# A change to a kernel

A Trainium2 kernel in raw Bass. Each change is traced through the code before it is run; then its result is given, and at the end why.

## The inputs

From the reference program:

~~~python
D_MODEL = 1024
BATCH = 1
SEQ = 128
DEPTH = 2
DEC_BATCH = 1
DEC_SEQ = 512
PAST_LEN = 128
GRID_W = 64
N_DIR = 2
N_ADA = 6
RMS_EPS = 1e-6
N_A_LAYERS = (DEPTH + 1) // 2
N_B_LAYERS = DEPTH // 2
A_HEADS = 8
A_DK = D_MODEL // 16
A_DV = D_MODEL // A_HEADS
A_CHUNK = 64
A_QK = A_HEADS * A_DK
A_V = A_HEADS * A_DV
A_COLS = 2 * A_QK + 2 * A_V + 2 * N_DIR * A_HEADS
B_HEAD_DIM = 64
B_HEADS = D_MODEL // B_HEAD_DIM
B_LORA_W = 64
B_LORA_A = 64
B_LORA_G = 128
B_DECAY_SCALE = 0.606531
B_LN_EPS = 64e-5
D_FF = 128 * ((8 * D_MODEL // 3 + 127) // 128)
N_EXPERTS = 8
TOP_K = 2
D_FF_EXPERT = D_FF // 2
kernel_name = 'bidir_mlstm_rwkv7_prefix_diffusion_step'
~~~

The reference program's inputs, by name, type and shape:

~~~text
x_prompt: float32 [1, 128, 1024]
x_sample: float32 [1, 512, 1024]
state_mlstm_C: float32 [1, 1, 2, 8, 64, 128]
state_mlstm_n: float32 [1, 1, 2, 8, 64]
state_mlstm_m: float32 [1, 1, 2, 8]
state_rwkv_S: float32 [1, 1, 2, 16, 64, 64]
c: float32 [1, 1024]
c_ctx: float32 [1024]
w_ada: float32 [2, 1024, 6144]
b_ada: float32 [2, 6144]
g_norm1: float32 [2, 1024]
g_norm2: float32 [2, 1024]
w_m_in: float32 [1, 1024, 3104]
b_m_in: float32 [1, 3104]
g_m_head: float32 [1, 1024]
w_m_out: float32 [1, 1024, 1024]
mu_rwkv: float32 [1, 6, 1024]
w_rkv: float32 [1, 3, 1024, 1024]
w_decay0: float32 [1, 2, 1024]
w_decay1: float32 [1, 2, 1024, 64]
w_decay2: float32 [1, 2, 64, 1024]
w_iclr0: float32 [1, 2, 1024]
w_iclr1: float32 [1, 2, 1024, 64]
w_iclr2: float32 [1, 2, 64, 1024]
w_gate1: float32 [1, 1024, 128]
w_gate2: float32 [1, 128, 1024]
k_k: float32 [1, 1024]
k_a: float32 [1, 1024]
r_k: float32 [1, 16, 64]
g_ln_x: float32 [1, 1024]
b_ln_x: float32 [1, 1024]
w_rwkv_out: float32 [1, 1024, 1024]
w_ff_gu: float32 [1, 1024, 5632]
w_ff_down: float32 [1, 2816, 1024]
w_router: float32 [1, 1024, 8]
b_router: float32 [1, 8]
w_exp_gu: float32 [1, 8, 1024, 2816]
w_exp_down: float32 [1, 8, 1408, 1024]
g_final: float32 [1024]
~~~

## The kernel

This version passes the check below. Parts that the changes do not touch are left out, as marked.

~~~python
from contextlib import ExitStack
import numpy as np
import concourse.bass as bass
from concourse import mybir
F32 = mybir.dt.float32
ALU = mybir.AluOpType
ACT = mybir.ActivationFunctionType
AX = mybir.AxisListType
P = 128
D = 1024
KT = D // P
LAT, CTX = 512, 128
# ... lines 13 to 16 left out
AH, DK, DV = 8, 64, 128
CH = TOK // P
BH, HD = 16, 64
# ... lines 20 to 22 left out
DFF = 2816
FT = DFF // P
NE = 8
ET = DFF // 2 // P
IN_TILES = 26
CAP = 192
# ... lines 29 to 34 stand in the diff
_at = 0
for _name, _w in (("ident", 128), ("ones", 128), ("headones", 128), ("headmean", 128), ("center", 128),
# ... lines 37 to 41 left out
VEC = {}
# ... lines 43 to 48 left out
N_VEC = _at
class Steps:
    def __init__(self, sem, names):
        self.sem, self.names, self.at = sem, names, {n: k + 1 for k, n in enumerate(names)}
        assert len(self.at) == len(names)
# ... lines 54 to 58 left out
    def wait(self, eng, name, lap=0):
        eng.wait_ge(self.sem, lap * len(self.names) + self.at[name])
# ... lines 61 to 157 left out
def build(nc, A):
    with ExitStack() as ctx:
# ... lines 160 to 166 left out
        vec = sb("vec", [P, N_VEC])
        wrouter = sb("wrouter", [P, KT, NE])
        scond = sb("scond", [P, KT, 32])
# ... lines 170 to 174 left out
        NA = 34560
        arena = sb("arena", [P, NA])
        PS = ctx.enter_context(nc.psum_tensor("PS", [P, 8, 512], F32))
        psf = PS[:].rearrange("p b n -> p (b n)")
        def cst(name, rows=slice(0, P)):
            a, w = CONST[name]
            return const[rows, a:a + w]
# ... lines 182 to 212 left out
        r.at = vaug_at + ADA_SLOTS * KT * 256 + 2 * 256
# ... lines 214 to 242 left out
        ada_region = arena[:, vaug_at:vaug_at + ADA_SLOTS * KT * 256 + 2 * 256]
# ... lines 244 to 249 stand in the diff
        hid_f = r(FT, TOK)
        sums_at = r.at
        ff_t = [r(KT // 2, HT) for _ in range(3)]
# ... lines 253 to 258 stand in the diff
        S1d, S2d, S4d = (r(FT // 2, P) for _ in range(3))
# ... lines 260 to 264 left out
        MA = r(UNITS, 2, HD)
        kbt_at = r.at
        KBt = r(UNITS, 2, HD)
        la_at = r.at
        LA = r(UNITS, 2, HD)
# ... lines 270 to 272 left out
        QM = r(UNITS, 2, HD)
        St = r(UNITS, HD)
        rkv1 = r(3, TOK)
        split = r.at
# ... lines 277 to 305 left out
        def eyes(i):
            return cst("eye64").unsqueeze(1).unsqueeze(1).to_broadcast([P, 2, len(PAIRS[i][0]), HD])
# ... lines 308 to 314 left out
        assert r.at <= split, (r.at, split)
        rkv_t = blocks(arena[:, r.at:], 3)
        assert r.at + 3 * KT // 2 * HT <= split + 3 * TOK
        r = Region()
        hn2 = r(KT, TOK)
        rout_t, rout_u = blocks(arena[:, 10 * TOK:], 3), rows4(arena[:, 16 * TOK:])
# ... lines 321 to 327 left out
        routed = r.at
# ... lines 329 to 331 left out
        r.at = routed
# ... lines 333 to 336 left out
        xe = r(KT, CAP)
# ... lines 338 to 343 stand in the diff
        slots_in, placed = sem("slots_in"), sem("placed")
# ... lines 345 to 348 left out
        ada_slab_ready = [sem(f"ada_slab_ready{k}") for k in range(ADA_SLOTS)]
        ada_slab1_ready = sem("ada_slab1_ready")
        ada_used, ada_copied, ada_t, ada_done = sem("ada_used"), sem("ada_copied"), sem("ada_t"), sem("ada_done")
# ... lines 352 to 354 left out
        norm_sq, norm_sum, norm_std = sem("norm_sq"), sem("norm_sum"), sem("norm_std")
# ... lines 356 to 373 left out
        mpe, mact, mdve, mpool = (Steps(sem(f"mlstm_{n}"), s) for n, s in zip(("pe", "act", "dve", "pool"), mlstm_steps()))
# ... lines 375 to 390 left out
        zeroed = sem("zeroed")
# ... lines 392 to 409 left out
        base, after = {}, []
        for name, slab_tiles in (("ada", [2] * 48), ("in", [2] * 13), ("mout", [2] * 4), ("ff", [2] * FT), ("ffd", [1] * 8),
                                 ("rkv", [2] * 12), ("lora", [2, 1]), ("rout", [2] * 4), ("moe", [2] * 15 * NE)):
            base[name] = after[-1] if after else 0
# ... lines 414 to 420 stand in the diff
            eng.wait_ge(slab_ready[n % RING], 16 * (n // RING + 1))
# ... lines 422 to 433 left out
        def ffd_slab(n):
            return ring[:, (FFD0 + n) % RING, :].rearrange("p (a kt n) -> p a kt n", a=2, kt=FT // 2)
# ... lines 436 to 439 left out
        def stream(sp, dram, first, count, width):
            n0 = slab_n["sp"]
            def load(k, slot):
                src = dram[k + first] if isinstance(k, int) else dram[bass.ds(k + first, 1)].rearrange("a p n -> p (a n)")
                sp.dma_start(ring[:, slot, 0:width], src).then_inc(slab_ready[slot], 16)
            need = lambda n: after[n - RING] if n >= RING else 0
            k = 0
            while k < count:
                rest = (count - k) // RING
                step = {need(n0 + k + RING * i + u) - need(n0 + k + RING * (i - 1) + u)
                        for i in range(1, rest) for u in range(RING)}
                if rest > 1 and len(step) == 1 and need(n0 + k) > 0:
                    grow = step.pop()
                    with sp.Fori(0, rest) as i:
                        for u in range(RING):
                            sp.wait_ge(tiles_done, i * grow + need(n0 + k + u))
                            load(i * RING + (k + u), (n0 + k + u) % RING)
                    k += rest * RING
                else:
                    if need(n0 + k):
                        sp.wait_ge(tiles_done, need(n0 + k))
                    load(k, (n0 + k) % RING)
                    k += 1
            slab_n["sp"] += count
# ... lines 464 to 473 left out
        def mm_tile(pe, a, w, src, kt_n, last_wait=None, each=None):
            for kt in range(kt_n):
# ... lines 476 to 479 left out
                for lo, hi in HALVES:
                    m = pe.matmul(acc(a)[:, lo:hi], w(kt), src(kt, lo, hi), start=kt == 0, stop=kt == kt_n - 1)
# ... lines 482 to 484 left out
        def _(sp):
            k8 = A["k8"]
            W8 = KT * 256
            def ada_load(g):
# ... lines 489 to 494 stand in the diff
            sp.dma_start(x[:], A["x"]).then_inc(loaded, 16)
# ... lines 496 to 502 left out
            sp.wait_ge(ada_used, 1)
            ada_load(2)
            sp.dma_start(wrouter[:], A["wrouter"]).then_inc(wrouter_in, 16)
            for k in range(IN_SLABS):
                if k + RING < IN_SLABS:
# ... lines 508 to 514 stand in the diff
            mdve.wait(sp, "m11")
            sp.dma_start(A["m_out"][0:32], gf[0:32, TOK - 1:TOK], allow_slow_non_contiguous=True).then_inc(out_done, 16)
# ... lines 517 to 519 left out
            in_dve.wait(sp, "C22", IN_SLABS - 1)
            in_act.wait(sp, "c1", IN_SLABS - 1)
# ... lines 522 to 532 stand in the diff
            stream(sp, k8, 99, 2, W8)
            sp.wait_ge(zero_stored, 16 * 4)
# ... lines 535 to 552 left out
            for j in range(KT):
# ... lines 554 to 556 left out
                else:
                    last_dve.wait(sp, "yg", KT - 2)
                    stream(sp, k8, 101, 1, W8)
# ... lines 560 to 562 left out
                if j + 2 < KT:
                    rkv_load(j + 2)
# ... lines 565 to 571 stand in the diff
                for k in range(per):
                    slot = (n0 + k) % RING
                    sp.wait_ge(tiles_done, e * 30 + after[n0 + k - RING])
                    if k < ET:
                        src = k8[bass.ds(e * ET + (105 + k), 1)].rearrange("a p n -> p (a n)")
                        w = W8
                    else:
                        src = A["exd"][bass.ds(e * 4 + (k - ET), 1)].rearrange("a p n -> p (a n)")
                        w = SLAB
                    sp.dma_start(ring[:, slot, 0:w], src).then_inc(slab_ready[slot], 16)
# ... lines 582 to 586 left out
        def _(pool):
            pool.wait_ge(loaded, 32)
            mpool.done(pool.memset(glow[0:64], 1.0), "ones")
            for d in range(2):
                rows = slice(32 * d, 32 * d + 32)
                heads = cst("ident")[rows, 32 * d:32 * d + AH].unsqueeze(2).to_broadcast([32, AH, 64])
# ... lines 593 to 596 left out
            def one_hot_rows(d):
                rows = cst("ident")[bot, 64 + d * 32:64 + d * 32 + AH]
                return pool.tensor_copy(ng[bot, d], rows.unsqueeze(2).to_broadcast([64, AH, P]))
            def spread(n):
                d, c = MGRP[n]
                pick = cst("ident")[0:64, d * 32:d * 32 + AH].unsqueeze(2).to_broadcast([64, AH, P])
                return pool.tensor_tensor(ng[0:64, d], pick, negG[0:64, c * P:(c + 1) * P].unsqueeze(1).to_broadcast([64, AH, P]), ALU.mult)
            def weigh_k(n):
                d, c = MGRP[n]
                return pool.tensor_tensor(kw[:, n % 2].rearrange("p (h k) -> p h k", h=AH), ktok[:, c].rearrange("p (h k) -> p h k", h=AH),
                                          colw[:, c, 0, d * 32:d * 32 + AH].unsqueeze(2).to_broadcast([P, AH, DK]), ALU.mult)
# ... lines 608 to 614 left out
            mpool.wait(pool, "hot1")
            mdve.wait(pool, "negG")
# ... lines 617 to 623 stand in the diff
            mdve.wait(pool, "cols1")
            mdve.wait(pool, "T14")
            mpool.done(weigh_k(0), "kw0")
            mpool.done(weigh_k(1), "kw1")
            for u in range(NU):
# ... lines 629 to 640 left out
                if hf == 0 and n - 2 in SECOND:
                    mact.wait(pool, f"rs{n - 2}")
                    hh = rows_of_heads(n - 2)
                    mpool.done(pool.tensor_tensor(hh, hh, ms[:, MGRP[n - 2][1]].unsqueeze(2).to_broadcast([P, AH, DV]), ALU.mult), f"hn{n - 2}")
            mdve.wait(pool, f"h{NU - 1}")
# ... lines 646 to 651 stand in the diff
                pool.dma_start(A["rows"].rearrange("(q p a) n -> q p (a n)", p=P, a=3)[q], zeros).then_inc(zero_stored, 16)
            pool.wait_ge(zero_stored, 16 * 4)
            for j in range(KT):
                off = lambda lv, n: cst("off")[:, OFF[lv] * HD:(OFF[lv] + 1) * HD].unsqueeze(1).to_broadcast([P, n, HD])
                off2 = cst("off")[:, 0:HD].unsqueeze(1).unsqueeze(1)
# ... lines 657 to 659 left out
                for i in range(3):
                    gram_dve.wait(pool, f"GB{i}", j)
                    masks.done(pool.tensor_tensor(of_pair(LTm[:, 0], i), of_pair(LA[:, :, 0], i), off2.to_broadcast([P, 2, len(PAIRS[i][0]), HD]), ALU.mult), f"off2{i}")
# ... lines 663 to 676 left out
            with pool.If(1 - dense):
                def rows(k, c):
                    return bass.IndirectOffsetOnAxis(ap=rows_i[:, k * CH + c:k * CH + c + 1].bitcast(mybir.dt.uint32), axis=0)
# ... lines 680 to 689 left out
        def _(pe):
# ... lines 691 to 702 left out
            def ada_group(group, bank):
                slab = ada_slab1 if group == 1 else ada_slab
                for q in range(4):
                    if group == 1:
                        pe.wait_ge(ada_slab1_ready, 64)
                    else:
                        pe.wait_ge(ada_slab_ready[q], 16 * max(group, 1))
                for kt in range(KT):
                    for q in range(4):
                        m = pe.matmul(PS[32 * q:32 * q + 32, bank, 0:256], scond[:, kt, :], slab[q][:, kt, :], start=kt == 0, stop=kt == KT - 1)
                m.then_inc(ada_used, 1)
            def ada_columns(group, bank):
                pe.wait_ge(ada_copied, group + 1)
# ... lines 716 to 721 stand in the diff
            ada_columns(1, 3)
# ... lines 723 to 730 left out
            def one_of_seven(name, k, n, src, tok, sums, each=None):
# ... lines 732 to 739 left out
                rhs = {"P1": src[:, 0:4, LO], "P2": src[:, 4:8, LO], "P3": src[:, 4:8, HI], "P5": tok[0], "P4": tok[2],
                       "P6": tok[1], "P7": src[:, 0:4, HI]}[name]
# ... lines 742 to 753 left out
            def normed(n, name, first):
                at = {"P1": 0, "P2": 4}.get(name)
                if not first or at is None:
                    return None
                return lambda i: pe.wait_ge(norm_done, 16 * n + 2 * (at + i) + 2)
# ... lines 759 to 765 left out
            for k in range(IN_SLABS):
                in_slab(k)
                g = ada_after(k)
                if g:
                    if g > 2:
                        pe.wait_ge(ada_done, g - 1)
# ... lines 772 to 784 stand in the diff
                src = (ws_r, gi)[kind]
                m = pe.transpose(PS[:, 6 + n // 8, (n % 8) * 64:(n % 8) * 64 + 64], src[0:64, c * P:(c + 1) * P],
                                 cst("ident", slice(0, 64))[:, 0:64])
# ... lines 788 to 799 left out
            for n, (c, kind) in enumerate(VK):
                if n >= 4:
                    (mdve if VK[n - 4][1] == "k" else mact).wait(pe, f"T{n - 4}")
                src = {"v0": v_[:, 0:4], "v1": v_[:, 4:8], "k": k_}[kind]
                for t in range(4):
                    m = pe.transpose(PS[:, n % 4, t * P:(t + 1) * P], src[:, t, c * P:(c + 1) * P], cst("ident"))
# ... lines 806 to 873 left out
            for k, n in enumerate(SECOND):
# ... lines 875 to 882 left out
                for h in range(AH):
                    m = pe.transpose(psf[:, (k % 3) * 1024 + h * P:(k % 3) * 1024 + (h + 1) * P], hs_t[:, c, h * DV:(h + 1) * DV], cst("ident"))
                mpe.done(m, f"hT{n}")
            mdve.wait(pe, "mo9")
            for k in range(4):
# ... lines 888 to 894 stand in the diff
                    if k == 0:
# ... lines 896 to 901 stand in the diff
            def ffd_bank_free(p, name):
                i = 7 * p + PRODUCTS.index(name) - 6
                if i < 0:
                    ffg_dve.wait(pe, KEPT_BY[SEVEN[7 + i]], FT - 1)
# ... lines 906 to 909 left out
            for p in range(4):
                w1, w2, first = ffd_slab(2 * p), ffd_slab(2 * p + 1), p == 0
                slab_wait(pe, FFD0 + 2 * p)
                if first:
                    ffg_dve.wait(pe, "h0", FT - 2)
                ffd_bank_free(p, "P1")
                ffd_pe.done(product(ffd_bank(p, "P1"), w1[:, 0], hid_pair[:, :, 0, LO], half_k), "P1")
                if first:
                    ffg_dve.wait(pe, "h0", FT - 1)
# ... lines 919 to 1226 left out
                    ro_pe.done(one_of_seven(name, k, RO0 + k, gk, rout_t, ro_sums), name)
# ... lines 1228 to 1233 stand in the diff
                for lo, hi in HALVES:
                    m = pe.matmul(psf[0:NE, lo:hi], wrouter[:, kt, :], hn2[:, kt, lo:hi], start=kt == 0, stop=kt == KT - 1)
            m.then_inc(logits_rows, 1)
            def token_major(n):
# ... lines 1238 to 1240 left out
                for t in range(4):
                    m = pe.transpose(PS[:, 3 + n % 5, t * P:(t + 1) * P], hn2[:, half * 4 + t, c * P:(c + 1) * P], cst("ident"))
                m.then_inc(hnt_t, 1)
            token_major(0)
            pe.wait_ge(logits_copied, 1)
# ... lines 1246 to 1251 stand in the diff
            oh = one_hot.rearrange("p c e -> p (c e)")
            pe.matmul(PS[:, 0, 0:CH * NE], cst("strict0"), oh, start=True, stop=False)
            for back in range(1, CH):
                pe.matmul(PS[:, 0, back * NE:CH * NE], cst("ones"), oh[:, 0:(CH - back) * NE], start=False, stop=back == CH - 1)
            for c in range(CH):
                m = pe.matmul(PS[:, 1, 0:NE], cst("ones"), one_hot[:, c], start=c == 0, stop=c == CH - 1)
            m.then_inc(counted, 1)
            for n in range(5, 2 * CH):
# ... lines 1260 to 1265 stand in the diff
                    for c in range(CH):
                        m = pe.matmul(PS[:, (1, 2, 6, 7)[i], t * 256:t * 256 + CAP], hnt[:, c, kt * P:(kt + 1) * P], place[:, c],
# ... lines 1268 to 1273 stand in the diff
                pe.wait_ge(hnt_ready, 2 * CH)
                pe.wait_ge(comb_ready, 1)
                for e in range(NE):
                    pe.wait_ge(free["cb"], e + 1)
                    for c in range(CH):
                        m = pe.matmul(acc(e % 3)[:, c * P:(c + 1) * P], comb_w[:, c, e:e + 1].to_broadcast([P, P]), cst("ident"),
# ... lines 1280 to 1317 left out
            with pe.Else():
# ... lines 1319 to 1358 left out
                with pe.Fori(1, NE) as e:
                    pe.wait_ge(xg_in, e * 32 + 32)
                    for i in range(4):
                        if i == 2:
                            pe.wait_ge(yo_dve, e * 2 + 2)
                        for t in range(2):
                            b0 = t * 256
# ... lines 1366 to 1378 left out
                for c in range(CH):
                    pe.wait_ge(combine, 2 * c + 2)
                    for half in range(2):
                        if c > 1:
                            pe.wait_ge(outs_used, 2 * (c - 2) + half + 1)
                        for t in range(4):
                            m = pe.transpose(out_bank(c, half)[:, t], hnt[:, c, (4 * half + t) * P:(4 * half + t + 1) * P], cst("ident"))
# ... lines 1386 to 1390 left out
        def _(act):
            def norm_a(n, buf, done=None, at=0):
                for kt in range(KT):
                    if done:
                        act.wait_ge(done, at + kt + 1)
                    act.activation(buf[:, kt], x[:, kt], ACT.Square).then_inc(norm_sq, 1)
                norm_root(n)
            def norm_root(n):
# ... lines 1399 to 1401 left out
                act.activation(rstd[:], rstd[:], ACT.Exp, scale=-0.5).then_inc(norm_std, 1)
            act.wait_ge(vec_in, 16)
            act.wait_ge(cond_zero, 1)
            act.activation(scond[:, :, 0:2], vcol("cond", 0, 2 * KT).rearrange("p (a b) -> p a b", b=2), ACT.Silu).then_inc(cond_ready, 1)
            act.wait_ge(loaded, 32)
            norm_a(0, hn)
            def copy_rows(group, bank):
                act.wait_ge(ada_used, group + 1)
                if group > 1:
                    act.wait_ge(ada_t, group - 1)
# ... lines 1412 to 1417 stand in the diff
                    for s, (lo, hi) in enumerate(HALVES):
# ... lines 1419 to 1445 left out
            def finish_in(k):
                for n in (2 * k, 2 * k + 1):
                    in_dve.wait(act, "C22" if n % 2 else "C12", k)
                    if n < 18:
                        act.activation(z[:, n], z[:, n], ACT.Copy, scale=DK ** -0.5).then_inc(in_fin, 1)
# ... lines 1451 to 1496 left out
            def residual_laps(n, buf, pe_steps, act_steps, dve_steps, u, tiles):
                for k in range(4):
# ... lines 1499 to 1501 left out
                    act_steps.done(act.activation(u[0], seven_bank(k, "P1"), ACT.Copy), "c1")
# ... lines 1503 to 1507 left out
            norm_root(1)
# ... lines 1509 to 1514 stand in the diff
                if k:
                    ffg_dve.wait(act, "U2", k - 1)
                ffg_act.done(act.activation(ff_u[0], seven_bank(k, "P1"), ACT.Copy), "c1")
# ... lines 1518 to 1521 left out
            for p in range(4):
# ... lines 1523 to 1525 left out
                ffd_act.done(act.activation(c1d, ffd_bank(p, "P1"), ACT.Copy), "c1")
# ... lines 1527 to 1537 left out
            for k in range(12):
# ... lines 1539 to 1541 left out
                rk_act.done(act.activation(rkv_u[0], seven_bank(k, "P1"), ACT.Copy), "c1")
# ... lines 1543 to 1579 left out
            def piece(j, n):
# ... lines 1581 to 1587 left out
                if kind == "V":
                    dst, src = Vt.rearrange("p (k r) n -> p r k n", r=2), PS[:, b:b + 2, 0:5 * HD].rearrange("p r (k n) -> p r k n", k=5)
                elif kind == "KB":
                    dst, src = of_pair(merged(KBt), i), bank_pair(b, i, P)
                else:
                    dst, src = of_pair(QM[:, :, int(kind == "MV")], i), bank_pair(b, i, HD)
# ... lines 1594 to 1622 left out
            for j in range(KT):
# ... lines 1624 to 1645 left out
                for i in range(3):
                    post_pe.wait(act, f"WU{i}", j)
                    post_act.done(act.activation(of_pair(merged(WU), i), bank_pair(2 * i, i, P), ACT.Copy, scale=-1.0), f"WU{i}")
# ... lines 1649 to 1664 left out
                    if nxt and n < len(PIECES):
                        piece(j + 1, n)
# ... lines 1667 to 1672 stand in the diff
            act.wait_ge(exp_in, 1)
            act.activation(e12, e12, ACT.Exp).then_inc(exp_done, 1)
            act.wait_ge(routes_ready, 1)
            dense = act.value_load(rows_i[0:1, 2 * CH:2 * CH + 1], min_val=0, max_val=1)
            with act.If(dense):
                credit(act, free["cb"], 3)
                for e in range(NE):
                    act.wait_ge(cb_full, e + 1)
                    act.activation(cb[:, e], acc(e % 3), ACT.Copy).then_inc(free["cb"], 1)
# ... lines 1682 to 1686 left out
            with act.Else():
                def rows_of(e, lo, hi):
                    if isinstance(e, int):
                        return A["rows"][e * CAP + lo:e * CAP + hi]
                    return A["rows"][bass.ds(e * CAP + lo, hi - lo)]
# ... lines 1692 to 1697 left out
                def expert(e, last):
                    for i in (0, 2):
                        act.wait_ge(xg_t, e * 4 + (i + 1))
                        src = PS[:, (1, 2, 6, 7)[i], :].rearrange("p (t n) -> p t n", t=2)[:, :, 0:CAP]
                        act.activation(xe[:, 2 * i:2 * i + 2], src, ACT.Copy).then_inc(xe_act, 1)
# ... lines 1703 to 1706 left out
                    for f in range(ET):
                        tile_done(act, "moe", e * 30 + (2 * f + 1))
                        act.activation(sge[:, f % 4], PS[:, f % 4, 0:CAP], ACT.Silu).then_inc(gate_done, 1)
                    for o in range(4):
                        tile_done(act, "moe", e * 30 + (2 * ET + 2 * o))
                        act.activation(yf[:, 2 * o], PS[:, 4, 0:CAP], ACT.Copy).then_inc(yf_act, 1)
                    for half in range(2):
# ... lines 1714 to 1716 left out
                        act.activation(yo[:, 0, half * 512:half * 512 + 512], PS[:, 4 + half, :], ACT.Copy).then_inc(yo_act, 1)
# ... lines 1718 to 1725 left out
                def first_row(c):
                    act.wait_ge(gathered[c], 32)
                    act.activation(hnt[:, c], hnt[:, c], ACT.Copy, scale=p1[:, c:c + 1]).then_inc(weighted, 1)
# ... lines 1729 to 1745 left out
        def _(dve):
# ... lines 1747 to 1756 left out
            def norm_v(n, buf):
                dve.wait_ge(norm_std, n + 1)
                for kt in range(KT):
                    dve.tensor_tensor(buf[:, kt], x[:, kt], rstd[:], ALU.mult).then_inc(norm_x, 1)
            dve.memset(scond[:].rearrange("p a b -> p (a b)"), 0.0).then_inc(cond_zero, 1)
# ... lines 1762 to 1861 left out
                    add_square(n, buf, 6)
# ... lines 1863 to 1874 stand in the diff
                link(dve.tensor_scalar(gs[:, la, w], mods[:, la, 3 * w + 1], 1.0, None, ALU.add))
                link(dve.tensor_tensor(gs[:, la, w], gs[:, la, w], g.unsqueeze(2).to_broadcast([P, KT, 2]), ALU.mult))
            for g in range(2):
                ada_columns(g, 2 + g)
            dve.wait_ge(ada_done, 2)
# ... lines 1880 to 1886 left out
            def gated_add(a, t, layer, kind):
                for s, (lo, hi) in enumerate(HALVES):
                    xs = x[:, t, lo:hi] if isinstance(t, int) else x[:, bass.ds(t, 1), lo:hi].rearrange("p a n -> p (a n)")
                    if isinstance(t, int):
                        ga = mods[:, layer, kind, t, s:s + 1]
                    else:
                        ga = mods[:].rearrange("p l k t s -> p (l k t s)")[:, bass.ds(t * 2 + ((layer * NADA + kind) * KT * 2 + s), 1)]
# ... lines 1894 to 1915 left out
            def gate_sums():
# ... lines 1917 to 1922 left out
                mdve.done(dve.tensor_tensor_scan(b_row[Z0], mr[Z0, 0:TOK], gf[Z0], 0.0, ALU.mult, ALU.add), "b0")
# ... lines 1924 to 1927 left out
            def gate_rows():
# ... lines 1929 to 1939 left out
                mp = mprev.unsqueeze(2)
# ... lines 1941 to 1945 left out
                mdve.done(dve.tensor_copy(gend.unsqueeze(2)[Z0], gch[Z0, :, P - 1:P]), "mprev5")
                mdve.done(dve.tensor_copy(gend.unsqueeze(2)[Z1], gch[Z1, :, 0:1]), "gend0")
                mdve.wait(dve, "gend0")
                mdve.done(dve.tensor_tensor(dec[R], mprev[R], gend[R], ALU.add), "gend1")
            in_pair(1, gate_sums)
# ... lines 1951 to 1957 stand in the diff
            cw = colw.rearrange("p c k r -> p (c k r)")
# ... lines 1959 to 1980 left out
            def masked_sum(u):
# ... lines 1982 to 1985 left out
                mdve.done(dve.tensor_tensor(Wt[:, u % 3], PS[:, 0, :].rearrange("p (i n) -> p i n", i=4),
                                            cst(f"neg{d}").unsqueeze(1).to_broadcast([P, 4, P]), ALU.add), f"mask{u}")
# ... lines 1988 to 2043 left out
            mdve.done(dve.tensor_tensor(rows_of_heads(9), rows_of_heads(9), ms[:, MGRP[9][1]].unsqueeze(2).to_broadcast([P, AH, DV]), ALU.mult), "hn9")
# ... lines 2045 to 2076 left out
            for k in range(FT):
# ... lines 2078 to 2081 left out
                if k + 1 < FT:
# ... lines 2083 to 2085 left out
                other_blocks(k, gate_f, hid_f[:, k], ff_u, ffg_pe, ffg_dve)
                for n, part in enumerate((LO, HI)):
# ... lines 2088 to 2093 stand in the diff
                fdt.done(dve.tensor_tensor(T1d[:, a:b], b12, b11, ALU.subtract), f"T1{g}")
                fdt.wait(dve, f"T1{g}")
# ... lines 2096 to 2099 left out
            bank = lambda name: ffd_bank(p, name)
            for p in range(4):
# ... lines 2102 to 2110 left out
                done("C11", add_gated(m1, 0, bank("P2"), 0, 5))
# ... lines 2112 to 2115 left out
                done("U2", dve.tensor_tensor(U2d, bank("P6"), c1d, ALU.add))
# ... lines 2117 to 2119 left out
                done("U3", dve.tensor_tensor(U3d, bank("P7"), U2d, ALU.add))
# ... lines 2121 to 2195 left out
            def log_decay(j, d):
# ... lines 2197 to 2203 left out
                src = T9 if d else T5
# ... lines 2205 to 2247 left out
            def piece(j, n):
# ... lines 2249 to 2254 left out
                src, dst = bank_pair(piece_bank(n), i, P), of_pair(merged(MA if kind == "GK" else LA), i)
# ... lines 2256 to 2282 left out
            for j in range(KT):
# ... lines 2284 to 2302 left out
                for i in range(3):
                    post_pe.wait(dve, f"PR{i}", j)
                    src = bank_pair((6, 0, 6)[i], i, P)
# ... lines 2306 to 2340 left out
            link(dve.tensor_tensor(lg, PS[:, 2, 0:CH * NE].rearrange("p (c e) -> p c e", c=CH),
                                   br.unsqueeze(1).to_broadcast([P, CH, NE]), ALU.add))
            wide_ = lambda a: a.unsqueeze(2).to_broadcast([P, CH, NE])
            def top(src, mx, oh):
                link(dve.tensor_reduce(mx, src, AX.X, ALU.max))
                link(dve.tensor_tensor(eq, src, wide_(mx), ALU.is_equal))
# ... lines 2347 to 2371 left out
            dve.wait_ge(slots_in, 16)
# ... lines 2373 to 2378 stand in the diff
            link(dve.tensor_tensor(p2, e12, p1, ALU.mult))
            dve.wait_ge(routes_ready, 1)
            dense = dve.value_load(rows_i[0:1, 2 * CH:2 * CH + 1], min_val=0, max_val=1)
            with dve.If(dense):
# ... lines 2383 to 2386 left out
                with dve.Fori(0, NE) as e:
                    for f in range(ET):
# ... lines 2389 to 2392 left out
                        dve.tensor_tensor(hid[:, f], hid[:, f], cb[:, bass.ds(e, 1)].rearrange("p a n -> p (a n)"),
# ... lines 2394 to 2400 left out
                dve.wait_ge(norm_std, 5)
# ... lines 2402 to 2407 left out
            with dve.Else():
                dve.sem_inc(pair_used, 1)
                credit(dve, yo_dve, 2)
                with dve.Fori(0, NE) as e:
                    for i in (1, 3):
                        dve.wait_ge(xg_t, e * 4 + (i + 1))
                        src = PS[:, (1, 2, 6, 7)[i], :].rearrange("p (t n) -> p t n", t=2)[:, :, 0:CAP]
                        dve.tensor_copy(xe[:, 2 * i:2 * i + 2], src).then_inc(xe_dve, 1)
                    for f in range(ET):
                        tile_done(dve, "moe", e * 30 + (2 * f + 1))
                        dve.wait_ge(gate_done, e * ET + (f + 1))
                        dve.tensor_tensor(hide[:, f], sge[:, f % 4], PS[:, f % 4, CAP:2 * CAP], ALU.mult).then_inc(pair_used, 1)
# ... lines 2420 to 2465 left out
def constants():
# ... lines 2467 to 2489 left out
    s = np.ones(IN_TILES)
# ... lines 2491 to 2494 left out
    put("code", np.arange(NE, 0, -1))
    return c
def slab8(w):
    n = w.shape[1] // 256
    return w.reshape(KT, P, n, 256).transpose(2, 1, 0, 3).reshape(n, P, KT * 256)
def feat(v):
    return v.reshape(-1, P).T
def layout(i):
    a = {k: np.asarray(v) for k, v in i.items()}
    out = {}
    xs = np.concatenate([a["x_sample"][0], a["x_prompt"][0]])
    out["x"] = np.ascontiguousarray(xs.T.reshape(KT, P, TOK).transpose(1, 0, 2))
    win, bin_ = a["w_m_in"][0], a["b_m_in"][0]
    wi, bi = np.zeros((D, IN_TILES * P), np.float32), np.zeros(IN_TILES * P, np.float32)
    wi[:, 2 * P:], bi[2 * P:] = win[:, :3072], bin_[:3072]
    for kind in range(2):
        for d in range(2):
            src = 3072 + kind * 16 + d * AH
            dst = kind * P + d * 32
            wi[:, dst:dst + AH], bi[dst:dst + AH] = win[:, src:src + AH], bin_[src:src + AH]
    gu = a["w_ff_gu"][0].reshape(D, 2, FT, P).transpose(0, 2, 1, 3).reshape(D, 2 * DFF)
    rkv = a["w_rkv"][0].transpose(1, 0, 2).reshape(D, 12 * 256)
    lo = np.zeros((D, 512), np.float32)
    lo[:, 0:64], lo[:, 64:128] = a["w_decay1"][0, 0], a["w_decay1"][0, 1]
# ... lines 2519 to 2525 stand in the diff
    out["wrouter"] = np.ascontiguousarray(a["w_router"][0].reshape(KT, P, NE).transpose(1, 0, 2))
    l2 = np.stack([a["w_decay2"][0].reshape(P, D), a["w_iclr2"][0].reshape(P, D), a["w_gate2"][0]])
    out["l2"] = np.ascontiguousarray(l2.reshape(3, P, KT, P).transpose(2, 1, 0, 3))
    C0 = np.concatenate([a["state_mlstm_C"][0, 0], a["state_mlstm_n"][0, 0][..., None]], -1)
    out["C0"] = np.ascontiguousarray(C0.reshape(2, 4, 2, DK, DV + 1).transpose(2, 3, 0, 1, 4).reshape(P, 2, 4 * (DV + 1)))
    S = a["state_rwkv_S"][0, 0].reshape(2, KT, 2, HD, HD)
    S0 = np.ascontiguousarray(S.transpose(1, 2, 4, 0, 3).reshape(KT, P, 2, HD))
    out["S0"] = S0
    v = np.zeros((P, N_VEC), np.float32)
    def put(name, val):
        at, w = VEC[name]
        v[:, at:at + w] = val
    put("cond", np.stack([feat(a["c"][0]), feat(a["c_ctx"])], -1).reshape(P, 2 * KT))
# ... lines 2539 to 2544 left out
    at = VEC["m0"][0]
    v[0:AH, at], v[32:32 + AH, at] = a["state_mlstm_m"][0, 0, 0], a["state_mlstm_m"][0, 0, 1]
    out["vec"] = v
    out["const"] = constants()
    out["slots"] = np.ascontiguousarray(np.broadcast_to(np.arange(CAP, dtype=np.float32), (P, CAP)))
    return out
OUTS = {"y": (P, KT, TOK), "C_out": (P, 2, 4 * (DV + 1)), "m_out": (64, 1), "S_out": (KT, P, 2, HD)}
def restore(r):
    y = r["y"].transpose(1, 0, 2).reshape(D, TOK).T
    C = r["C_out"].reshape(2, DK, 2, 4, DV + 1).transpose(2, 3, 0, 1, 4).reshape(2, AH, DK, DV + 1)
    m = r["m_out"][:, 0].reshape(2, 32)[:, :AH]
    S = r["S_out"].reshape(KT, 2, HD, 2, HD).transpose(3, 0, 1, 4, 2)
# ... lines 2557 to 2559 left out
def declare(nc, arrays):
    A = {n: nc.dram_tensor(f"in_{n}", a.shape, F32, kind="ExternalInput").ap() for n, a in arrays.items()}
    A.update({n: nc.dram_tensor(n, s, F32, kind="ExternalOutput").ap() for n, s in OUTS.items()})
    A["rows"] = nc.dram_tensor("expert_rows", (NE * CAP, D), F32, kind="Internal").ap()
    A["rkv_s"] = nc.dram_tensor("rkv_s", (KT, P, 3, TOK), F32, kind="Internal").ap()
# ... lines 2565 to 2573 left out
~~~

## The check

Each version is built for the chip and then run in the instruction-level simulator with its race detector on. The run must end, and the outputs must be finite and agree with the reference within bounds. A version can fail by a data race, a semaphore race, a deadlock, NaN or inf, wrong values, a read of memory that it has not written, or a refusal by the build. The simulator fills memory that was never written with NaN and refuses most reads of bytes that still belong to an earlier tile.

## Change 1, to the kernel above

~~~diff
--- before.py
+++ after.py
@@ -29,6 +29,9 @@
 RING = 3
 ADA_SLOTS = 4
 IN_SLABS = 13
+EARLY = (0, 1, 2, 3, 4, 6, 7, 9, 10)
+LATE = (5, 8, 11)
+GROUPS = EARLY + LATE
 SLAB = 22 * P
 NEG = -1e30
 CONST = {}
@@ -244,6 +247,13 @@
         slab_of = lambda a, k: a[:, k * KT * 256:(k + 1) * KT * 256].rearrange("p (kt n) -> p kt n", kt=KT)
         ada_slab = [slab_of(ada_region, k) for k in range(ADA_SLOTS)]
         ada_slab1 = [slab_of(z[:, 13:26].rearrange("p a b -> p (a b)"), k) for k in range(ADA_SLOTS)]
+        late_at = {9: (25472, 27520, 29568, 31616), 10: (10240, 12288, 14336, 23040), 11: (12288, 14336, 16384, 18432)}
+        SPLIT_KT, split_at = 5, 33664
+        def late_tile(group, q, kt):
+            at = late_at[group][q] + kt * 256
+            if group == 10 and q == 3 and kt >= SPLIT_KT:
+                at = split_at + (kt - SPLIT_KT) * 256
+            return arena[:, at:at + 256]
         ada_rows = ada_region[:, ADA_SLOTS * KT * 256:][:, 0:2 * 256].rearrange("p (g n) -> p g n", g=2)
         r = Region()
         hn_f = r(KT, TOK)
@@ -253,6 +263,9 @@
         ff_u = [r(HT) for _ in range(4)]
         ff_s4 = r(4 * P)
         gate_f = r(TOK)
+        late_rows = {9: hid_f[:, FT - 2, 0:256], 10: hid_f[:, FT - 1, 0:256]}
+        late_bank = {9: PS[:, 7, 256:512], 10: PS[:, 6, 0:256], 11: PS[:, 5, 0:256]}
+        late_turned = {9: PS[:, 7, 0:256], 10: PS[:, 6, 256:512], 11: PS[:, 0, 256:512]}
         hid_pair = hid_f.rearrange("p (i a) n -> p i a n", a=2)
         r.at = sums_at
         T1d, T2d, T4d = (r(FT // 2, HT) for _ in range(3))
@@ -338,6 +351,7 @@
         hide = r(ET, CAP)
         yf = r(KT, CAP)
         sge = r(4, CAP)
+        late_rows[11] = sge.rearrange("p a b -> p (a b)")[:, 0:256]
         slots, place, where0 = r(CAP), r(CH, CAP), r(CH)
         rows_i = sb("rows_i", [P, 2 * CH + 1], mybir.dt.int32)
         vec_in, loaded, wrouter_in = sem("vec_in"), sem("loaded"), sem("wrouter_in")
@@ -414,7 +428,7 @@
             for t in slab_tiles:
                 after.append((after[-1] if after else 0) + t)
         def ada_after(k):
-            return None if k % 6 == 5 or k >= 12 else 2 + k // 6 * 5 + k % 6
+            return None if k % 6 == 5 or k >= 8 else 2 + k // 6 * 5 + k % 6
         IN0, MO0, FF0 = 48, 48 + IN_SLABS, 48 + IN_SLABS + 4
         FFD0, RK0, RO0 = FF0 + FT, FF0 + FT + 8, FF0 + FT + 8 + 12 + 2
         def slab_wait(eng, n):
@@ -489,6 +503,13 @@
                 for q in range(ADA_SLOTS):
                     slab, ready = (ada_slab1[q], ada_slab1_ready) if g == 1 else (ada_slab[q], ada_slab_ready[q])
                     sp.dma_start(slab.rearrange("p kt n -> p (kt n)"), k8[4 * g + q]).then_inc(ready, 16)
+            def late_load(g):
+                for q in range(ADA_SLOTS):
+                    a, whole = late_at[g][q], (g, q) != (10, 3)
+                    n = W8 if whole else SPLIT_KT * 256
+                    sp.dma_start(arena[:, a:a + n], k8[4 * g + q][:, 0:n]).then_inc(ada_slab_ready[q], 16)
+                    if not whole:
+                        sp.dma_start(arena[:, split_at:split_at + W8 - n], k8[4 * g + q][:, n:]).then_inc(ada_slab_ready[q], 16)
             def in_load(k):
                 sp.dma_start(ring[:, k % RING, 0:W8], k8[48 + k]).then_inc(slab_ready[k % RING], 16)
             sp.dma_start(vec[:], A["vec"]).then_inc(vec_in, 16)
@@ -508,7 +529,7 @@
                     tile_done(sp, "in", 2 * k + 1)
                     in_load(k + RING)
                 g = ada_after(k)
-                if g and g + 1 < 12:
+                if g and g + 1 < len(EARLY):
                     sp.wait_ge(ada_used, g + 1)
                     ada_load(g + 1)
             slab_n["sp"] += 48 + 13
@@ -522,11 +543,15 @@
             sp.dma_start(x[:], A["x"]).then_inc(x_back, 16)
             mpe.wait(sp, f"C{NU - 1}")
             mpool.wait(sp, f"add{NU - 1}")
-            stream(sp, k8, 61, 4, W8)
+            stream(sp, k8, 61, 3, W8)
             mdve.wait(sp, f"C{NU - 1}")
             sp.dma_start(A["C_out"], Cst[:, :, 1, :]).then_inc(out_done, 16)
+            mdve.wait(sp, "hn9")
+            late_load(9)
             sp.wait_ge(out_done, 48)
             credit(sp, states_out, 1)
+            late_load(10)
+            stream(sp, k8, 64, 1, W8)
             stream(sp, k8, 65, 22, W8)
             stream(sp, A["ffd"], 0, 8, SLAB)
             stream(sp, k8, 87, 12, W8)
@@ -565,7 +590,9 @@
             sp.wait_ge(st_out, 16 * KT)
             last_dve.wait(sp, "yg", KT - 1)
             sp.dma_start(slots, A["slots"]).then_inc(slots_in, 16)
-            stream(sp, k8, 102, 3, W8)
+            stream(sp, k8, 102, 2, W8)
+            late_load(11)
+            stream(sp, k8, 104, 1, W8)
             with sp.Fori(0, NE) as e:
                 n0 = slab_n["sp"]
                 per = 15
@@ -617,7 +644,7 @@
             mpool.done(spread(0), "ng0")
             mpool.done(spread(1), "ng1")
             mpool.wait(pool, "ng1")
-            pool.wait_ge(ada_used, 12)
+            pool.wait_ge(ada_used, len(EARLY))
             mpool.done(pool.memset(vaug[:, :, :, DV:DV + 1], 1.0), "vones")
             mpe.wait(pool, "T14")
             mpool.done(pool.memset(Cst[:, :, 1, :], 0.0), "czero")
@@ -646,6 +673,7 @@
             mpool.done(add_back(NU - 1), f"add{NU - 1}")
             zeros = arena[:, NA - 3 * D:NA]
             pool.wait_ge(norm_std, 2)
+            pool.wait_ge(ada_used, 11)
             pool.memset(zeros, 0.0).then_inc(zeroed, 1)
             pool.wait_ge(zeroed, 1)
             for q in range(NE * CAP // (3 * P)):
@@ -716,6 +744,18 @@
                 for h in range(2):
                     m = pe.transpose(PS[:, bank, h * P:(h + 1) * P], ada_rows[:, group % 2, h * P:(h + 1) * P], cst("ident"))
                 m.then_inc(ada_t, 1)
+            def late_group(group):
+                for q in range(4):
+                    pe.wait_ge(ada_slab_ready[q], 16 * (group + (q == 3 and group > 9)))
+                for kt in range(KT):
+                    for q in range(4):
+                        m = pe.matmul(late_bank[group][32 * q:32 * q + 32], scond[:, kt, :], late_tile(group, q, kt), start=kt == 0, stop=kt == KT - 1)
+                m.then_inc(ada_used, 1)
+            def late_columns(group):
+                pe.wait_ge(ada_copied, group + 1)
+                for h in range(2):
+                    m = pe.transpose(late_turned[group][:, h * P:(h + 1) * P], late_rows[group][:, h * P:(h + 1) * P], cst("ident"))
+                m.then_inc(ada_t, 1)
             ada_group(0, 0)
             ada_group(1, 1)
             ada_columns(0, 2)
@@ -772,13 +812,13 @@
                         ada_columns(g - 1, 7)
                         pe.wait_ge(ada_copied, g)
                     ada_group(g, 6)
-            pe.wait_ge(ada_done, 11)
-            ada_columns(11, 7)
+            pe.wait_ge(ada_done, len(EARLY) - 1)
+            ada_columns(len(EARLY) - 1, 7)
             slab_n["pe"] += 48 + 13
             in_act.wait(pe, "c1", IN_SLABS - 1)
             in_dve.wait(pe, "C22", IN_SLABS - 1)
             pe.wait_ge(in_fin, 4)
-            pe.wait_ge(ada_done, 12)
+            pe.wait_ge(ada_done, len(EARLY))
             mact.wait(pe, "dec")
             for n in range(10):
                 c, kind = n // 2, n % 2
@@ -888,7 +928,10 @@
                 for name in SEVEN[2:] if k == 0 else SEVEN:
                     mout_product(k, name)
             slab_n["pe"] += 4
+            late_group(9)
             norm(1)
+            pe.wait_ge(norm_std, 2)
+            late_group(10)
             for k in range(FT):
                 for name in SEVEN:
                     bank_free(k, name, ffg_act, ffg_dve, KEPT_BY)
@@ -896,6 +939,9 @@
                         tokens_wait(name, ffg_tok)
                     m = one_of_seven(name, k, FF0 + k, hn_f, ff_t, ffg_sums, normed(1, name, k == 0))
                     ffg_pe.done(m, name)
+                if k == 1:
+                    late_columns(9)
+                    late_columns(10)
             slab_n["pe"] += FT
             half_k = FT // 2
             part_of = lambda i: next(g for g, (a, b) in enumerate(FFD_PARTS) if a <= i < b)
@@ -1228,6 +1274,7 @@
             slab_n["pe"] += 4
             norm(3)
             ro_dve.wait(pe, "m2", 3)
+            late_group(11)
             pe.wait_ge(wrouter_in, 16)
             for kt in range(KT):
                 pe.wait_ge(norm_done, 48 + 2 * kt + 2)
@@ -1246,6 +1293,7 @@
             for c in range(CH):
                 m = pe.transpose(PS[:, 2, c * NE:(c + 1) * NE], logit_rows[0:NE, c * P:(c + 1) * P], cst("ident", slice(0, NE))[:, 0:NE])
             m.then_inc(logits_full, 1)
+            pe.wait_ge(ada_copied, len(GROUPS))
             for n in range(1, 5):
                 token_major(n)
             pe.wait_ge(onehot_ready, 1)
@@ -1260,6 +1308,7 @@
                 token_major(n)
             pe.wait_ge(hnt_ready, 2 * CH)
             pe.wait_ge(placed, 1)
+            late_columns(11)
             for i in range(4):
                 for t in range(2):
                     kt = 2 * i + t
@@ -1268,6 +1317,7 @@
                                       start=c == 0, stop=c == CH - 1)
                 m.then_inc(xg_t, 1)
             n0 = slab_n["pe"]
+            pe.wait_ge(ada_done, len(GROUPS))
             pe.wait_ge(routes_ready, 1)
             dense = pe.value_load(rows_i[0:1, 2 * CH:2 * CH + 1], min_val=0, max_val=1)
             with pe.If(dense):
@@ -1412,6 +1462,9 @@
                 act.activation(ada_rows[:, group % 2], PS[:, bank, 0:256], ACT.Copy).then_inc(ada_copied, 1)
             copy_rows(0, 0)
             copy_rows(1, 1)
+            def copy_late(group):
+                act.wait_ge(ada_used, group + 1)
+                act.activation(late_rows[group], late_bank[group], ACT.Copy).then_inc(ada_copied, 1)
             def norm_b(n, buf, layer, which):
                 for kt in range(KT):
                     act.wait_ge(norm_x, 8 * n + kt + 1)
@@ -1509,6 +1562,8 @@
             act.wait_ge(states_out, 1)
             act.wait_ge(mods_ready, 2)
             norm_b(1, hn_f, 0, 1)
+            copy_late(9)
+            copy_late(10)
             halves = (slice(0, HT), slice(HT, TOK))
             for k in range(FT):
                 ffg_pe.wait(act, "P1", k)
@@ -1667,6 +1722,7 @@
             residual_laps(3, hn2, ro_pe, ro_act, ro_dve, rout_u, rout_tiles)
             norm_root(3)
             norm_b(3, hn2, 1, 1)
+            copy_late(11)
             for n in range(2 * CH):
                 act.wait_ge(hnt_t, n + 1)
                 act.activation(hnt[:, n // 2, (n % 2) * 512:(n % 2) * 512 + 512], PS[:, 3 + n % 5, :], ACT.Copy).then_inc(hnt_ready, 1)
@@ -1863,12 +1919,12 @@
             norm_v(0, hn)
             sums_ahead(IN0, 0, in_pe, in_sums)
             mf = mods[:].rearrange("p l k t s -> p (l k t) s")
-            def ada_columns(group, bank):
+            def ada_columns(group, bank=None):
                 dve.wait_ge(ada_t, group + 1)
-                src = PS[:, bank, 0:256].rearrange("p (h q r) -> p q h r", h=2, q=4)[:, :, :, 0:2]
+                src = (late_turned[group] if bank is None else PS[:, bank, 0:256]).rearrange("p (h q r) -> p q h r", h=2, q=4)[:, :, :, 0:2]
                 b0 = VEC["b_ada"][0]
-                out = mf[:, bass.ds(group * 8, 8), :].rearrange("p (q h) s -> p q h s", h=2)
-                b = vec[:, bass.ds(group * 8 + b0, 8)].rearrange("p (q h) -> p q h", h=2).unsqueeze(3).to_broadcast([P, 4, 2, 2])
+                out = mf[:, bass.ds(GROUPS[group] * 8, 8), :].rearrange("p (q h) s -> p q h s", h=2)
+                b = vec[:, bass.ds(GROUPS[group] * 8 + b0, 8)].rearrange("p (q h) -> p q h", h=2).unsqueeze(3).to_broadcast([P, 4, 2, 2])
                 dve.tensor_tensor(out, src, b, ALU.add).then_inc(ada_done, 1)
             def norm_scale(la, w):
                 g = vcol("gn1" if w == 0 else "gn2", la * KT, KT)
@@ -1951,7 +2007,7 @@
             in_pair(2, gate_rows)
             for k in range(3, IN_SLABS):
                 in_pair(k)
-            ada_columns(11, 7)
+            ada_columns(len(EARLY) - 1, 7)
             mact.wait(dve, "dec")
             mdve.done(dve.tensor_tensor(decx[R], cst("ident")[R, 0:64].unsqueeze(1).to_broadcast([64, CH, 64]),
                                         dec[R].unsqueeze(2).to_broadcast([64, CH, 64]), ALU.mult), "decx")
@@ -2088,6 +2144,10 @@
                     ffg_act.wait(dve, f"sg{n}", k)
                     ffg_dve.wait(dve, f"C2{n + 1}", k)
                     ffg_dve.done(dve.tensor_tensor(hid_f[:, k, part], hid_f[:, k, part], gate_f[:, part], ALU.mult), f"h{n}")
+                if k == 2:
+                    ada_columns(9)
+                    ada_columns(10)
+                    dve.wait_ge(ada_done, 11)
             ffg_dve.wait(dve, "h1", FT - 1)
             for g, (a, b) in enumerate(FFD_PARTS):
                 b11, b12, b21, b22 = (hid_pair[:, a:b, n // 2, (LO, HI)[n % 2]] for n in range(4))
@@ -2373,6 +2433,8 @@
             for c in range(CH):
                 i = dve.tensor_scalar(place[:, c], slots, where0[:, c:c + 1], None, ALU.is_equal)
             i.then_inc(placed, 1)
+            ada_columns(11)
+            dve.wait_ge(ada_done, 12)
             dve.wait_ge(exp_done, 1)
             link(dve.tensor_scalar(p1, e12, 1.0, None, ALU.add))
             link(dve.reciprocal(p1, p1))
@@ -2519,7 +2581,8 @@
     lo[:, 128:192], lo[:, 192:256] = a["w_iclr1"][0, 0], a["w_iclr1"][0, 1]
     lo[:, 256:384] = a["w_gate1"][0]
     eg = a["w_exp_gu"][0].reshape(NE, D, 2, ET, P).transpose(0, 1, 3, 2, 4).reshape(NE, D, 2 * ET * P)
-    out["k8"] = np.concatenate([slab8(a["w_ada"][0]), slab8(a["w_ada"][1]), slab8(wi), slab8(a["w_m_out"][0]), slab8(gu),
+    ada = np.concatenate([slab8(a["w_ada"][0]), slab8(a["w_ada"][1])])
+    out["k8"] = np.concatenate([ada[4 * np.array(GROUPS)[:, None] + np.arange(4)].reshape(48, P, KT * 256), slab8(wi), slab8(a["w_m_out"][0]), slab8(gu),
                                 slab8(rkv), slab8(lo), slab8(a["w_rwkv_out"][0])] + [slab8(eg[e]) for e in range(NE)])
     out["ffd"] = np.ascontiguousarray(a["w_ff_down"][0].reshape(FT // 2, 2, P, 4, 2, P)[:, :, :, :, ::-1].transpose(3, 4, 2, 1, 0, 5).reshape(8, P, SLAB))
     out["exd"] = np.ascontiguousarray(a["w_exp_down"][0].reshape(NE, ET, P, 4, 256).transpose(0, 3, 2, 1, 4).reshape(NE * 4, P, SLAB))
~~~

### Trace

1. The diff, in its order.
- Constants: EARLY (9 groups), LATE (5, 8, 11), GROUPS.
- `late_at`, `late_tile`: arena slots for positions 9, 10 and 11, with tile (10, 3) split at kt 5.
- `late_rows`, `late_bank`, `late_turned`: two hid_f rows and sge; PSUM banks 7, 6, 5 and 0.
- `ada_after`: bound 12 becomes 8.
- SP: `late_load` on `ada_slab_ready[q]`; early loads bounded by 9; mout and rout streams split around the late loads.
- Pool: `ada_used` thresholds of 9, and a new wait for 11 before `zeros`.
- PE: `late_group`, `late_columns`, their calls and waits.
- ACT: `copy_late`. DVE: `ada_columns` with GROUPS, calls at k == 2 and after `placed`.
- Host: `k8` reordered by GROUPS.

2. Early count. `ada_after(k)` gives 2..6 for k = 0..4, None for 5, 7 for k = 6, 8 for k = 7, then None. With groups 0 and 1 that is nine. SP loads g + 1 only while it is below 9, so the last is 8. The tail `ada_columns(8, 7)` runs on PE and DVE, and `ada_done` reaches 9. Pool's wait for 9 is met.

3. Permutation. Each group makes 8 columns of `mf`, one kind of one layer. Positions 9, 10 and 11 are real groups 5, 8 and 11: kind 5 of layer 0, kind 2 of layer 1, kind 5 of layer 1. The host gather `4 * GROUPS + arange(4)` reshapes to 48 slabs, and the output and bias both index `GROUPS[group]`. The scale kinds 1 and 4 of both layers (1, 4, 7, 10) are early. Values line up.

4. Arena. Position 9 covers 25472..33664. Position 10 covers 10240..16384, 23040..24320 and 33664..34432, all below NA = 34560. hn_f is 0..5120, hid_f 5120..19200, ff_t 19200..23040, ff_u 23040..24320, and gate_f ends at 25472. So q3's first 5 * 256 = 1280 columns fit ff_u exactly, and the rest sits behind position 9. `late_rows[9]` is at 17920 and `late_rows[10]` at 18560, outside these slabs. hid_f rows 20 and 21 are rewritten only at k = 20 and 21, after DVE's `ada_done` wait of 11 at k = 2.

5. Does Pool's zero fill run over live slabs? `zeros` starts at 31488 and meets the end of q2 and q3 of position 9 and the split tail of 10. The added `pool.wait_ge(ada_used, 11)` follows the last matmul of position 10: nine early, one for 9, one for 10. That access is ordered.

6. PSUM. `ffd_bank_free` uses `7 * p + index - 6`, which suggests a six-bank rotation; the definition of `seven_bank` is left out. On that reading banks 6 and 7 are spare in the feed-forward. Position 9 uses bank 7, columns 256:512, and position 10 bank 6 after `norm_std` 2. Each q writes its own 32-partition quadrant, so the start flags do not clear one another; the Trainium skill's page "PSUM — Partial Sum Buffer" gives the clear per bank and quadrant. PE transposes wait on `ada_copied`, and DVE reads wait on `ada_t`.

7. Position 11. Bank 5 is copied before token_major(2) reaches it, because PE waits `ada_copied` 12 before n = 1. The turned half of bank 0 follows `placed`, and `ada_done` 12 precedes expert matmuls. The old owners of 12288..20480 are in left-out lines; nothing printed contradicts the placement.

8. Semaphore totals. Position 0 brings each `ada_slab_ready[q]` to 16, position 1 uses another semaphore, and positions 2..8 bring it to 128. Position 9 brings 144. Position 10 brings 160 for q < 3, and 176 for q = 3 because of two transfers. Position 11 brings 176 and 192. PE waits `16 * (group + (q == 3 and group > 9))`: 144 each; 160 and 176; 176 and 192. Final totals agree.

9. Can the wait for 144 be met by another transfer? SP issues `late_load(9)`, then `sp.wait_ge(out_done, 48)`, `credit(sp, states_out, 1)` and `late_load(10)`. `out_done` counts the state stores: C_out and the m_out stores. None waits on a position 9 slab or on PE's `late_group(9)`. SP has no wait on `ada_used` 10 or `ada_slab_ready` there. So for each q, the increments 128→144 and 144→160 are in flight on one semaphore together, and for q = 3 a third transfer joins.

10. Does issue from one queue order them? The Trainium skill's page "DMA: Bandwidth & Descriptors" says completion is not FIFO per issuing engine, that up to 16 engines each post a +1, and that two transfers in flight on one semaphore can let a wait pass before the first has landed. It asks for one semaphore per in-flight slot. For q = 0, twelve increments from position 9 and four from position 10 make 144, and PE would read slab columns not yet landed.

11. Do the earlier loads share this exposure? `ada_load(g + 1)` follows `sp.wait_ge(ada_used, g + 1)`, so PE has already consumed group g. `stream` waits on `tiles_done` before refilling a slot. The q3 pair of position 10 is waited for as a total, which is safe. Position 11 comes after streams whose `tiles_done` waits lie beyond `late_group(10)`. Only 9 against 10 overlaps.

12. Deadlock. PE needs mout slab 64 before `late_group(9)`. SP issues it after `late_load(10)`, whose preceding waits rest on mLSTM results and stores. No cycle appears, and the ACT copies precede PE's feed-forward needs.

13. Weighing. Arithmetic, banks and lifetimes close on the printed lines. The fault found is the intermediate wait for 144 with two unordered transfers on the same semaphore, present on every schedule as an ordering gap. The forecast is that the detector reports a semaphore race there; the remaining doubt is whether it treats one queue's transfers as ordered.

Verdict before the run: it fails with a semaphore race (chance of passing: 30 in 100).

### Result

The version passed the check. It also gave the right result on a Trainium2 chip.

## Why change 1 passed

A near version failed with a data race:

~~~text
RaceCondition: Single-core race (core 0)
READ(arena) without proper synchronization with prior op WRITE(arena) which is Pool instruction #47, but this READ is only synchronized with Pool instructions through #46.
Prior Instruction I-666 :  PL Memset wait:S[norm_std]>=2 out=[dt.float32@arena_set+31488:[[34560, 128], [1, 3072]]] mode=Const constant=0  update:S[zeroed]++1
Current Instruction I-2692 :  PE Matmult out=[dt.float32@PS_set+396288:[[4096, 32], [1, 256]]] in=[dt.float32@arena_set+33664:[[34560, 128], [1, 256]], dt.float32@scond_set+160:[[256, 128], [1, 32]]] start_tensor_calc=False stop_tensor_calc=False tile_size=(128, 32) tile_position=(0, 96) 
~~~

From that version to this one:

~~~diff
--- before.py
+++ after.py
@@ -265,5 +265,5 @@
         gate_f = r(TOK)
         late_rows = {9: hid_f[:, FT - 2, 0:256], 10: hid_f[:, FT - 1, 0:256]}
-        late_bank = {9: PS[:, 7, 256:512], 10: PS[:, 6, 0:256], 11: PS[:, 1, 256:512]}
+        late_bank = {9: PS[:, 7, 256:512], 10: PS[:, 6, 0:256], 11: PS[:, 5, 0:256]}
         late_turned = {9: PS[:, 7, 0:256], 10: PS[:, 6, 256:512], 11: PS[:, 0, 256:512]}
         hid_pair = hid_f.rearrange("p (i a) n -> p i a n", a=2)
@@ -674,4 +674,5 @@
             zeros = arena[:, NA - 3 * D:NA]
             pool.wait_ge(norm_std, 2)
+            pool.wait_ge(ada_used, 11)
             pool.memset(zeros, 0.0).then_inc(zeroed, 1)
             pool.wait_ge(zeroed, 1)
@@ -1293,4 +1294,5 @@
                 m = pe.transpose(PS[:, 2, c * NE:(c + 1) * NE], logit_rows[0:NE, c * P:(c + 1) * P], cst("ident", slice(0, NE))[:, 0:NE])
             m.then_inc(logits_full, 1)
+            pe.wait_ge(ada_copied, len(GROUPS))
             for n in range(1, 5):
                 token_major(n)
@@ -1303,9 +1305,9 @@
                 m = pe.matmul(PS[:, 1, 0:NE], cst("ones"), one_hot[:, c], start=c == 0, stop=c == CH - 1)
             m.then_inc(counted, 1)
-            late_columns(11)
             for n in range(5, 2 * CH):
                 token_major(n)
             pe.wait_ge(hnt_ready, 2 * CH)
             pe.wait_ge(placed, 1)
+            late_columns(11)
             for i in range(4):
                 for t in range(2):
~~~

The tightest new access is the split tail of tile (10, 3). `split_at` is 33664, and `zeros = arena[:, NA - 3 * D:NA]` starts at 34560 - 3072 = 31488, so Pool's memset covers both that tail and the end of position 9. Both sides wait for `norm_std` 2: Pool before the memset, PE before `late_group(10)`. That wait alone puts no order between them.

The near version lacked `pool.wait_ge(ada_used, 11)`. Its message names exactly this pair: the Pool memset at 31488 and a PE matmul reading 33664. Here `ada_used` reaches 11 only with the last matmul of position 10 (nine early groups, then 9 and 10), so the zeros come after every read of positions 9 and 10; position 11's slabs end at 20480, below the zeros.

The count of 144 on `ada_slab_ready[q]` is likely kept right by issue order. SP issues `late_load(9)`, `late_load(10)`, then `stream(sp, k8, 64, 1, W8)`. Slab 64 is the last mout slab, whose products come before `late_group(9)`. The Trainium skill (DMA: Bandwidth & Descriptors) says that a semaphore increment lands only after every earlier write from its SDMA engine, and that a 128-partition tile uses all 16. A full count for slab 64 therefore covers both late loads. Slab 104 after `late_load(11)` does the same.

The trace in hindsight. Steps 10 and 13 went wrong. Step 9's facts hold, and the two loads can be in flight together, but it looked for the order only in SP's waits between them. From that, step 10 concluded that "PE would read slab columns not yet landed". It assumed that PE could reach its 144 wait with position 9 unfinished.

Step 12 already held the answer: "PE needs mout slab 64 before `late_group(9)`. SP issues it after `late_load(10)`". The hunk moves slab 64 there by turning `stream(sp, k8, 61, 4, W8)` into 3 plus 1. The page cited in step 10 also gives the strongly ordered increment. With 16 engines each, slab 64's full count means that `ada_slab_ready` already stands at 160, or 176 for q = 3, so the mixed fill is past. Step 13 carried the error into the verdict: the gap at the wait for 144 is not "present on every schedule".

Step 11's "Only 9 against 10 overlaps" holds for transfers in flight, but no overlap remains at the wait. Step 5 closed the zero fill correctly. Which of these orders the checker counts is not stated by any message.

To carry over. When two DMA transfers share a semaphore, check what the waiting engine must already have waited for: a full count from a later 16-engine transfer on the same queue can prove both landed. For a reused region, check that its next writer waits for the new last reader.
